# A change to a kernel

A Trainium2 kernel in Tile for eight cores. Each change is traced through the code before it is run; then its result is given, and at the end why.

## The inputs

From the reference program:

~~~python
D_MODEL = 1024
BATCH = 1
SEQ = 256
DEPTH = 1
DEC_BATCH = 1
DEC_SEQ = 2048
PAST_LEN = 128
D_MIX = D_MODEL
N_MIXERS = 4
D_BRANCH = D_MIX // N_MIXERS
N_GROUPS = 4
D_GROUP = D_BRANCH // N_GROUPS
POOL_WINDOWS = (2, 4, 8, 16)
CHUNK = 128
GRID_W = 64
NA_KH_MAX = 8
NA_KW = 16
N_IN_SLICES = 11
D_IN = N_IN_SLICES * D_BRANCH
RMS_EPS = 1e-6
LN_EPS = 1e-5
kernel_name = "hybrid_parallel_group_encoder"
_first_inputs = setup_float32
_narrow_inputs = setup_float32
_drawn_inputs = setup_float32
def setup_float32(seed: int = 0) -> dict:
    key = jax.random.key(0)
    ks = jax.random.split(key, 17)
    f32 = jnp.float32
    n = lambda k, s: jax.random.normal(k, s, f32)
    return {
        "x_prompt": n(ks[0], (BATCH, SEQ, D_MODEL)),
        "x_sample": n(ks[1], (DEC_BATCH, DEC_SEQ, D_MODEL)),
        "c_prompt": n(ks[2], (BATCH, D_MODEL)),
        "c_sample": n(ks[3], (DEC_BATCH, D_MODEL)),
        "norm_g": 1.0 + 0.02 * n(ks[4], (DEPTH, D_MODEL)),
        "w_ada": n(ks[5], (DEPTH, D_MODEL, 3 * D_MODEL)) * (0.5 * D_MODEL ** -0.5),
        "b_ada": 0.02 * n(ks[6], (DEPTH, 3 * D_MODEL)),
        "w_in": n(ks[7], (DEPTH, D_MODEL, D_IN)) * D_MODEL ** -0.5,
        "w_out": n(ks[8], (DEPTH, D_MIX, D_MODEL)) * D_MIX ** -0.5,
        "pool_w": n(ks[9], (DEPTH, N_GROUPS, D_GROUP, D_GROUP)) * D_GROUP ** -0.5,
        "pool_scale": 1.0 + 0.02 * n(ks[10], (DEPTH, D_BRANCH)),
        "sgu_norm_g": 1.0 + 0.02 * n(ks[11], (DEPTH, D_BRANCH)),
        "sgu_w": n(ks[12], (DEPTH, N_GROUPS, CHUNK, CHUNK)) * CHUNK ** -0.5,
        "sgu_b": 1.0 + 0.02 * n(ks[13], (DEPTH, N_GROUPS, CHUNK)),
        "fnet_w": n(ks[14], (DEPTH, N_GROUPS, D_GROUP, D_GROUP)) * D_GROUP ** -0.5,
        "na_rpb": 0.1 * n(ks[15], (DEPTH, N_GROUPS, 2 * NA_KH_MAX - 1, 2 * NA_KW - 1)),
        "final_norm_g": 1.0 + 0.02 * n(ks[16], (D_MODEL,)),
    }
def setup_float32(seed=0):
    import zlib
    import numpy as np
    out = dict(_first_inputs(seed))
    spreads = {}
    factors = {'norm_g': 8.0,
     'b_ada': 4.513,
     'pool_scale': 8.0,
     'sgu_norm_g': 8.0,
     'sgu_b': 8.0,
     'na_rpb': 8.0,
     'final_norm_g': 2.864}
    for name, (base, spread) in spreads.items():
        noise = np.random.default_rng([zlib.crc32(name.encode()), seed]).standard_normal(out[name].shape)
        drawn = base * np.exp(spread * noise) if base else spread * noise
        out[name] = __import__('jax').numpy.asarray(drawn.astype(out[name].dtype))
    for name, factor in factors.items():
        out[name] = (out[name] * factor).astype(out[name].dtype)
    return out
def setup_float32(seed=0):
    out = dict(_narrow_inputs(seed))
    wider = {'pool_scale': 4.62,
     'sgu_norm_g': 6.08,
     'sgu_b': 6.27,
     'na_rpb': 7.51,
     'final_norm_g': 3.37}
    for name, times in wider.items():
        mean = out[name].mean()
        out[name] = (mean + times * (out[name] - mean)).astype(out[name].dtype)
    return out
def setup_float32(seed=0):
    import zlib
    import numpy as np
    out = dict(_drawn_inputs(seed))
    spreads = {}
    factors = {}
    for name, (base, spread) in spreads.items():
        noise = np.random.default_rng([zlib.crc32(name.encode()), seed]).standard_normal(out[name].shape)
        drawn = base * np.exp(spread * noise) if base else spread * noise
        out[name] = __import__('jax').numpy.asarray(drawn.astype(out[name].dtype))
    for name, factor in factors.items():
        out[name] = (out[name] * factor).astype(out[name].dtype)
    return out
def setup_inputs():
    return {k: jnp.asarray(v).astype(jnp.bfloat16) for k, v in setup_float32(0).items()}
~~~

## The kernel

This version passes the check below.

~~~python
import numpy as np
import ml_dtypes
from concourse import mybir
import concourse.bass as bass
from concourse.libnrt import PhysicalAddress, get_dma_mask_from_physical, logical_to_physical_core_id
BF = mybir.dt.bfloat16
F32 = mybir.dt.float32
AF = mybir.ActivationFunctionType
ALU = mybir.AluOpType
AX = ("core_a", "core_b", "hbm")
G8 = [list(range(8))]
NEG = -1.0e30
def input_shard_spec():
    return {"w_ada": (None, None, AX), "b_ada": (None, AX)}
def _bf(a):
    return np.ascontiguousarray(np.asarray(a, dtype=np.float64).astype(np.float32)).astype(ml_dtypes.bfloat16)
def _tables():
    t = {}
    t["ident"] = _bf(np.eye(128))
    p = np.arange(128)[:, None, None]
    lt = np.arange(8)[None, :, None]
    l = lt * 128 + p
    par, m = np.meshgrid(np.arange(2), np.arange(128), indexing="ij")
    ct = np.zeros((8, 128, 8, 2, 256))
    for i in range(8):
        k = (256 * i + 2 * m + par).reshape(-1)[None, None, :]
        ang = 2 * np.pi * ((l * k) % 2048) / 2048
        ct[i, :, :, 0] = np.cos(ang)
        ct[i, :, :, 1] = np.sin(ang)
    t["dft"] = _bf(ct)
    pt = np.zeros((8, 128, 2, 2, 32))
    l2 = np.arange(2)[None, :, None] * 128 + np.arange(128)[:, None, None]
    for i in range(8):
        k = (32 * i + np.arange(32))[None, None, :]
        ang = 2 * np.pi * ((l2 * k) % 256) / 256
        pt[i, :, :, 0] = np.cos(ang)
        pt[i, :, :, 1] = np.sin(ang)
    c = np.arange(64)
    C = np.cos(2 * np.pi * np.outer(c, c) / 64)
    Sn = -np.sin(2 * np.pi * np.outer(c, c) / 64)
    bd = np.zeros((128, 2, 128))
    for h in range(2):
        bd[64 * h:64 * h + 64, 0, 64 * h:64 * h + 64] = C
        bd[64 * h:64 * h + 64, 1, 64 * h:64 * h + 64] = Sn
    hm = np.ones((8, 128, 32))
    hm[0, :, 0:8] = 0
    hm[7, :, 8:16] = 0
    hm[0, :, 16:24] = 0
    hm[7, :, 24:32] = 0
    ic = np.zeros((8, 128, 2, 288))
    for i in range(8):
        for g, w in enumerate((2, 4, 8, 16)):
            for L, n, o in ((2048, 256, 0), (256, 32, 256)):
                tt = n * i + np.arange(n)
                lo = np.clip(tt - w // 2, 0, L)
                hi = np.clip(tt - w // 2 + w, 0, L)
                ic[i, 64 * (g % 2):64 * (g % 2) + 64, g // 2, o:o + n] = 1.0 / (hi - lo)
    cm = np.zeros((128, 2, 40))
    for half in range(2):
        cc = 32 * half + 31 - np.arange(32)
        cst = np.clip(cc - 8, 0, 48)
        kc = np.arange(64)
        ok = (kc[None] >= cst[:, None]) & (kc[None] < cst[:, None] + 16)
        mm = np.where(ok, 0.0, NEG)
        cm[:, half] = np.tile(mm[:, (0 if half == 0 else 24):(40 if half == 0 else 64)], (4, 1))
    sel = np.zeros((8, 128, 4))
    sel[:, :, 1] = 1
    sel[:, :, 3] = 1
    sel[0, :, 0], sel[0, :, 1] = 1, 0
    sel[7, :, 2], sel[7, :, 3] = 1, 0
    rep = lambda a: np.broadcast_to(a.reshape(1, 128, -1), (8, 128, a.size // 128))
    t["blob"] = _bf(np.concatenate([hm, sel, rep(cm), rep(bd), ic.reshape(8, 128, -1), pt.reshape(8, 128, -1)], axis=2))
    return t
def kernel(tc, ins, outs):
    nc = tc.nc
    T = {k: nc.inline_tensor(v, name="tab_" + k) for k, v in _tables().items()}
    POOLE = [mybir.EngineType.Pool]
    def popc(m):
        return bin(m).count("1")
    def phys(arm, rank):
        base = arm.logical - arm.logical % 8
        return PhysicalAddress.from_phys(
            logical_to_physical_core_id(base + rank, arm.pa.node_id, trn_type="TRN2"), arm.pa.node_id)
    def send(cc, arm, d, dst, src, sem, local=None):
        t = phys(arm, d)
        m = get_dma_mask_from_physical(arm.pa.phys, t.phys)
        cc.remote_dma(dst, src, remote_sem=sem, pid=t.pnc, routing_id=t.rid, dma_engine_mask=m, local_sem=local)
        return popc(m)
    def expect(arm, plan):
        r = arm.logical % 8
        return sum(popc(get_dma_mask_from_physical(phys(arm, s).phys, arm.pa.phys))
                   for s in range(8) for e in plan(s) if e[0] == r)
    import contextlib
    es = contextlib.ExitStack()
    with es:
        es.enter_context(tc.manual_schedule())
        sb = es.enter_context(tc.sbuf_pool(name="sb", bufs=1))
        wk = es.enter_context(tc.sbuf_pool(name="wk", bufs=2))
        ps = es.enter_context(tc.psum_pool(name="ps", bufs=8))
        def S(name, shape, dt=BF):
            return sb.tile(shape, dt, name=name)
        def P(shape, dt=F32, name="pb"):
            return ps.tile(shape, dt, name=name, tag="bank")
        xe = S("xe", [128, 2, 8, 256])
        wada = xe[:].rearrange("p a b c -> p (a b c)")[:, 0:3072].rearrange("p (k c) -> p k c", k=8)
        cvec = S("cvec", [128, 2, 8])
        xt = S("xt", [128, 3, 1024])
        bada = S("bada", [1, 384])
        wsrc = ins["w_ada"][0].rearrange("(p k) c -> p k c", k=8)
        ident = S("ident", [128, 128])
        rows = S("rows", [12, 128])
        ones = S("ones", [1, 2])
        ssq = S("ssq", [128, 3], F32)
        mhalf = S("mhalf", [128, 1], F32)
        zz = S("zz", [1, 128])
        dmy = S("dmy", [1, 2])
        cth = S("cth", [128, 2, 8])
        csil = S("csil", [128, 2, 8])
        bdw = S("bdw", [128, 2, 2, 128])
        qbd = S("qbd", [128, 2, 9, 4, 32])
        pbias = S("pbias", [128, 4, 64])
        pbufs = [S("pb%d" % i, [128, 8, 64]) for i in range(4)]
        for tl, v in [(ones, 1.0), (mhalf, -0.5), (ssq, 1.0), (zz, 0.0), (qbd, 0.0), (bdw, 0.0), (pbias, NEG)] + [(pb, 0.0) for pb in pbufs]:
            nc.vector.memset(tl[:], v)
        nc.sync.dma_start(out=ident[:], in_=T["ident"][:, :])
        for h in range(2):
            nc.sync.dma_start(out=wada[:, 4 * h:4 * h + 4], in_=wsrc[:, 4 * h:4 * h + 4])
        nc.gpsimd.dma_start(out=cvec[:, 0, :], in_=ins["c_sample"][0].rearrange("(p k) -> p k", k=8))
        nc.gpsimd.dma_start(out=cvec[:, 1, :], in_=ins["c_prompt"][0].rearrange("(p k) -> p k", k=8))
        pidA = nc.scalar.partition_id()
        for t in range(2):
            nc.scalar.dma_start(out=xt[:, t, :], in_=ins["x_sample"][0, bass.ds(pidA * 256 + 128 * t, 128), :])
        nc.scalar.dma_start(out=xt[0:32, 2, :], in_=ins["x_prompt"][0, bass.ds(pidA * 32, 32), :])
        nc.scalar.dma_start(out=xt[32:40, 2, :], in_=ins["x_prompt"][0, bass.ds((pidA * 32 + 248) % 256, 8), :])
        pidP = nc.gpsimd.partition_id()
        nc.gpsimd.dma_start(out=xt[40:48, 2, :], in_=ins["x_prompt"][0, bass.ds((pidP * 32 + 32) % 256, 8), :])
        nc.gpsimd.dma_start(out=xt[48:56, 2, :], in_=ins["x_sample"][0, bass.ds((pidP * 256 + 2040) % 2048, 8), :])
        nc.gpsimd.dma_start(out=xt[56:64, 2, :], in_=ins["x_sample"][0, bass.ds((pidP * 256 + 256) % 2048, 8), :])
        nc.scalar.activation(out=dmy[:], in_=ones[:], func=AF.Gelu_apprx_tanh)
        nc.scalar.activation(out=cth[:], in_=cvec[:], func=AF.Tanh, scale=0.5)
        nc.vector.scalar_tensor_tensor(out=csil[:], in0=cth[:], scalar=1.0, in1=cvec[:], op0=ALU.add, op1=ALU.mult)
        nc.vector.tensor_scalar(out=csil[:], in0=csil[:], scalar1=0.5, scalar2=None, op0=ALU.mult)
        nc.sync.dma_start(out=bada[:], in_=ins["b_ada"][:, :])
        nc.sync.dma_start(out=rows[0:8], in_=ins["norm_g"][0].rearrange("(k p) -> k p", p=128))
        winb = S("winb", [128, 4, 8, 256])
        A_IN, A_G, B_U, B_V, B_G, C_IN, C_G, D_Q, D_K, D_V, D_G = range(11)
        ORDER = (D_V, D_K, C_IN, B_V, D_Q, A_IN, B_U, D_G, B_G, A_G, C_G)
        win = {s: winb[:, i % 4] for i, s in enumerate(ORDER)}
        def load_win(s):
            nc.sync.dma_start(out=win[s], in_=ins["w_in"][0][:, s * 256:(s + 1) * 256].rearrange("(k p) c -> p k c", p=128))
        load_win(D_V)
        nc.sync.dma_start(out=rows[8:10], in_=ins["pool_scale"][0].rearrange("(k p) -> k p", p=128))
        nc.sync.dma_start(out=rows[10:12], in_=ins["sgu_norm_g"][0].rearrange("(k p) -> k p", p=128))
        scr = nc.dram_tensor("rpb_scr", [1, 2048], BF)
        nc.gpsimd.dma_start(out=scr[0:1, 64:1924], in_=ins["na_rpb"].rearrange("o h a b -> o (h a b)"))
        pad = scr[0:1, 0:1]
        nc.gpsimd.dma_start(out=bass.AP(tensor=pad.tensor, offset=pad.offset, ap=[[2048, 1], [1924, 2], [1, 64]]), in_=zz[0:1, :].rearrange("o (a b) -> o a b", a=2))
        blob = S("blob", [128, 1076])
        pidS = nc.sync.partition_id()
        nc.sync.dma_start(out=blob[:], in_=T["blob"][bass.ds(pidS, 1)].rearrange("o p c -> (o p) c"))
        hmask = blob[:, 0:32]
        cmask = blob[:, 36:116].rearrange("p (h c) -> p h c", h=2)
        cs64 = blob[:, 116:372].rearrange("p (f c) -> p f c", f=2)
        icnt = blob[:, 372:948].rearrange("p (a c) -> p a c", a=2)
        dftp = blob[:, 948:1076].rearrange("p (l f c) -> p l f c", l=2, f=2)
        sel = S("sel", [128, 4], F32)
        btab = S("btab", [128, 2, 15, 40])
        rtab = S("rtab", [128, 15, 48])
        mod_s = S("mod_s", [128, 3, 2], F32)
        modl = S("modl", [128, 8, 6], F32)
        landx = S("landx", [128, 8, 512])
        vE = S("vE", [128, 6, 256])
        kT = [S("kT%d" % ct, [128, 12, 64]) for ct in range(2)]
        landkp = S("landkp", [128, 8, 64])
        landpp = S("landpp", [128, 2, 768])
        kp = S("kp", [128, 2, 32])
        gx = S("gx", [128, 2, 256])
        pp = S("pp", [32, 3, 256])
        halo = [ap for tl in (kT[0], kT[1]) for ap in (tl[:, 0:4, :], tl[:, 8:12, :])] + [vE[:, 0:2, :], vE[:, 4:6, :]]
        def plan_m(r):
            return [((r + j) % 8, modl[:, r, :], mod_s[:].rearrange("p t i -> p (t i)")) for j in range(8)]
        def plan_kv(r):
            out = []
            for d in range(8):
                prv = d - 1 if d else 1
                nxt = d + 1 if d < 7 else 6
                for src_rank, s0 in ((prv, 0), (nxt, 8)):
                    if src_rank == r:
                        for ct in range(2):
                            out.append((d, kT[ct][:, s0:s0 + 4, :], kT[ct][:, 4:8, :]))
                        out.append((d, vE[:, s0 // 2:s0 // 2 + 2, :], vE[:, 2:4, :]))
            for j in range(8):
                out.append(((r + j) % 8, landkp[:, r, :], kp[:].rearrange("p a b -> p (a b)")))
            return out
        def plan_x(r):
            return [((r + j) % 8, landx[:, r, :], gx[:].rearrange("p t c -> p (t c)")) for j in range(8)]
        def plan_p(r):
            return [((r + j) % 8, landpp[32 * (r % 4):32 * (r % 4) + 32, r // 4, :], pp[:].rearrange("p a b -> p (a b)")) for j in range(8)]
        ces = es.enter_context(contextlib.ExitStack())
        coll = ces.enter_context(tc.collective(replica_groups=G8, shared_outs=[modl[:], landx[:], landkp[:], landpp[:]] + halo, sems=5))
        def exchange(plan, sem, acq):
            for arm in tc.SwitchCoreId(POOLE, n=128):
                r = arm.logical % 8
                sent[arm.logical] = sent.get(arm.logical, 0) + sum(send(coll, arm, d, dst, src, sem, coll.sems[4]) for d, dst, src in plan(r))
                coll.wait_inc(sem, expect(arm, plan), acquire=acq)
        mps = P([128, 3, 2])
        for t in range(3):
            for k in range(8):
                nc.tensor.matmul(mps[:, t, :], wada[:, k, t * 128:(t + 1) * 128], csil[:, :, k], start=(k == 0), stop=False)
            nc.tensor.matmul(mps[:, t, :], bada[0:1, t * 128:(t + 1) * 128], ones[:], start=False, stop=True)
        junk = S("junk", [128, 1024])
        junk2 = S("junk2", [128, 1024])
        rstd = S("rstd", [128, 3], F32)
        xn = S("xn", [128, 3, 1024])
        NTOK = (128, 128, 64)
        cps = P([128, 16], BF)
        nc.tensor.transpose(cps[:, 0:8], rows[0:8], ident[0:8, 0:8])
        cols = S("cols", [128, 16], F32)
        def rstd_a(t):
            nc.vector.tensor_scalar(out=rstd[:, t:t + 1], in0=ssq[:, t:t + 1], scalar1=1.0 / 1024, scalar2=1e-6, op0=ALU.mult, op1=ALU.add)
        def rstd_b(t):
            nc.gpsimd.tensor_tensor(out=rstd[:, t:t + 1], in0=rstd[:, t:t + 1], in1=mhalf[:], op=ALU.pow)
        def f_xn(t):
            n = NTOK[t]
            nc.vector.tensor_scalar(out=xn[0:n, t], in0=xt[0:n, t], scalar1=rstd[0:n, t:t + 1], scalar2=None, op0=ALU.mult)
        nc.scalar.activation(out=junk[:], in_=xt[:, 1], func=AF.Square, accum_out=ssq[:, 1:2])
        nc.vector.tensor_tensor_reduce(out=junk2[:], in0=xt[:, 0], in1=xt[:, 0], scale=1.0, scalar=0.0, op0=ALU.mult, op1=ALU.add, accum_out=ssq[:, 0:1])
        nc.scalar.activation(out=junk[0:64], in_=xt[0:64, 2], func=AF.Square, accum_out=ssq[0:64, 2:3])
        nc.vector.tensor_copy(out=mod_s[:], in_=mps[:])
        rstd_a(0)
        for s in ORDER[1:4]:
            nc.vector.tensor_copy(out=win[s][0:1, 0, 0:1], in_=mod_s[0:1, 2, 0:1])
            load_win(s)
        sent = {}
        exchange(plan_m, coll.sems[0], [modl[:]])
        modv = modl[:].rearrange("p r (t i) -> p (r t) i", i=2)
        warm = P([128, 512])
        tpA = [P([128, 4, 256], BF), P([128, 4, 256], BF)]
        tpB = P([128, 8, 64], BF)
        rstd_a(1)
        for t in range(2):
            rstd_b(t)
            f_xn(t)
        nc.vector.tensor_copy(out=cols[:, 0:8], in_=cps[:, 0:8])
        rstd_a(2)
        rstd_b(2)
        def f_tp(t):
            n = NTOK[t]
            for k in range(8):
                dst = tpA[k // 4][:, k % 4, t * 128:(t + 1) * 128] if t < 2 else tpB[:, k, :]
                nc.tensor.transpose(dst, xn[0:n, t, k * 128:(k + 1) * 128], ident[0:n, 0:n])
        f_tp(0)
        f_tp(1)
        for i in range(2):
            nc.tensor.matmul(warm[:], ident[:], qbd[:].rearrange("p a b c d -> p (a b c d)")[:, 0:512], start=True, stop=True)
        for h in range(4):
            src = scr[0:1, 0:1]
            src = bass.AP(tensor=src.tensor, offset=src.offset + 64 - 24 + 465 * h, ap=[[1, 32], [31, 15], [1, 48]])
            nc.scalar.dma_start(out=rtab[32 * h:32 * h + 32], in_=src)
        amul = S("amul", [128, 8, 2], F32)
        nc.vector.scalar_tensor_tensor(out=amul[:], in0=modv[:, 8:16, :], scalar=1.0,
                                       in1=cols[:, 0:8].rearrange("p (k o) -> p k o", o=1).broadcast_to([128, 8, 2]),
                                       op0=ALU.add, op1=ALU.mult)
        hT = S("hT", [128, 8, 320])
        sguw = S("sguw", [128, 4, 128])
        bB = S("bB", [128, 2, 128])
        for k in (0, 4, 1, 5, 2, 6, 3, 7):
            if k == 2:
                f_xn(2)
                f_tp(2)
            src = tpA[k // 4][:, k % 4, :]
            if k < 4:
                nc.vector.tensor_scalar(out=hT[:, k, 0:256], in0=src, scalar1=amul[:, k, 0:1], scalar2=modv[:, k, 0:1], op0=ALU.mult, op1=ALU.add)
            else:
                nc.scalar.activation(out=hT[:, k, 0:256], in_=src, func=AF.Identity, scale=amul[:, k, 0:1], bias=modv[:, k, 0:1])
        for lo, hi, idx in ((256, 304, 1), (304, 320, 0)):
            n = hi - lo
            nc.vector.tensor_tensor(out=hT[:, :, lo:hi], in0=tpB[:, :, lo - 256:hi - 256], in1=amul[:, :, idx:idx + 1].broadcast_to([128, 8, n]), op=ALU.mult)
            nc.vector.tensor_tensor(out=hT[:, :, lo:hi], in0=hT[:, :, lo:hi], in1=modv[:, 0:8, idx:idx + 1].broadcast_to([128, 8, n]), op=ALU.add)
        gb = S("gb", [128, 8, 2])
        nc.vector.tensor_scalar(out=gb[:], in0=modv[:, 16:24, :], scalar1=0.5, scalar2=None, op0=ALU.mult)
        bias = S("bias", [128, 4, 2, 8, 40])
        def proj_ch(s, ct, n=288):
            p_ = P([128, 512])
            for k in range(8):
                nc.tensor.matmul(p_[:, 0:n], win[s][:, k, ct * 128:(ct + 1) * 128], hT[:, k, 0:n], start=(k == 0), stop=(k == 7))
            return p_
        def proj_tok(s, t):
            p_ = P([128, 512])
            for k in range(8):
                nc.tensor.matmul(p_[:, 0:256], hT[:, k, t * 128:t * 128 + 128], win[s][:, k, :], start=(k == 0), stop=(k == 7))
            return p_
        prm = P([128, 3, 2, 32])
        def proj_prm(i, s):
            for ct in range(2):
                for k in range(8):
                    nc.tensor.matmul(prm[:, i, ct, :], win[s][:, k, ct * 128:(ct + 1) * 128], hT[:, k, 256:288], start=(k == 0), stop=(k == 7))
        for t in range(2):
            p_ = proj_tok(D_V, t)
            nc.scalar.copy(out=vE[:, 2 + t, :], in_=p_[:, 0:256])
        proj_prm(1, D_V)
        load_win(D_Q)
        for ct in range(2):
            p_ = proj_ch(D_K, ct)
            nc.scalar.copy(out=kT[ct][:, 4:8, :].rearrange("p s c -> p (s c)"), in_=p_[:, 0:256])
            nc.vector.tensor_copy(out=kp[:, ct, :], in_=p_[:, 256:288])
        exchange(plan_kv, coll.sems[1], halo + [landkp[:]])
        load_win(A_IN)
        gBt = S("gBt", [128, 1024])
        gB = gBt[:]
        for hf in range(2):
            gps = P([128, 512])
            for k in range(4):
                nc.tensor.matmul(gps[:, k * 128:(k + 1) * 128], gb[:, 4 * hf + k, 0:1].broadcast_to([128, 128]), ident[:], start=True, stop=True)
            nc.scalar.copy(out=gB[:, hf * 512:(hf + 1) * 512], in_=gps[:])
        wout = S("wout", [128, 8, 1024])
        dft = S("dft", [128, 8, 2, 256])
        fng = S("fng", [128, 1024])
        dsrc = T["dft"][bass.ds(pidS, 1)].rearrange("o p a b c -> (o p) a b c")
        def load_wout(i):
            nc.sync.dma_start(out=wout[:, 2 * i:2 * i + 2], in_=ins["w_out"][0].rearrange("(k p) c -> p k c", p=128)[:, 2 * i:2 * i + 2])
        nc.vector.tensor_copy(out=sel[:], in_=blob[:, 32:36])
        for half in range(2):
            nc.vector.tensor_tensor(out=btab[:, half], in0=rtab[:, :, 8 - 8 * half:48 - 8 * half], in1=cmask[:, half:half + 1, :].broadcast_to([128, 15, 40]), op=ALU.add)
        def f_bias(a):
            nc.vector.tensor_copy(out=bias[:, a], in_=btab[:, :, 3:11, :])
            for lo, hi, d0, c0 in ((0, 4 - a, 11, 0), (8 - a, 8, 3 - a, 2)):
                if hi <= lo:
                    continue
                v = bias[:, a, :, lo:hi, :]
                nc.vector.tensor_scalar(out=v, in0=v, scalar1=sel[:, c0 + 1:c0 + 2], scalar2=None, op0=ALU.mult)
                for half in range(2):
                    nc.vector.scalar_tensor_tensor(out=bias[:, a, half, lo:hi, :], in0=btab[:, half, d0:d0 + hi - lo, :], scalar=sel[:, c0:c0 + 1], in1=bias[:, a, half, lo:hi, :], op0=ALU.mult, op1=ALU.add)
        f_bias(0)
        f_bias(1)
        for t in range(2):
            p_ = proj_tok(C_IN, t)
            nc.scalar.copy(out=gx[:, t, :], in_=p_[:, 0:256])
        exchange(plan_x, coll.sems[2], [landx[:]])
        nc.gpsimd.tensor_copy(out=pbias[:, :, bass.ds((pidP % 2) * 24, 40)], in_=btab[:, bass.ds(pidP % 2, 1), bass.ds(7 - pidP // 2, 4), :].rearrange("p o r c -> p (o r) c"))
        proj_prm(0, C_IN)
        load_win(B_U)
        gv = S("gv", [128, 3, 256], F32)
        for t in range(2):
            p_ = proj_tok(B_V, t)
            nc.scalar.activation(out=gv[:, t], in_=p_[:, 0:256], func=AF.Gelu_apprx_tanh)
        proj_prm(2, B_V)
        load_win(D_G)
        load_wout(0)
        prs = S("prs", [128, 3, 2, 32])
        nc.vector.tensor_copy(out=prs[:], in_=prm[:])
        def f_dq(ct):
            p_ = proj_ch(D_Q, ct)
            for hh in range(2):
                sl = slice(64 * hh, 64 * hh + 64)
                src = p_[sl, 0:288].rearrange("p (t q) -> p t q", q=32)[:, :, ::-1]
                if hh:
                    nc.scalar.mul(out=qbd[sl, ct, :, 2 * ct + hh, :], in_=src, mul=0.125)
                else:
                    nc.vector.tensor_scalar(out=qbd[sl, ct, :, 2 * ct + hh, :], in0=src, scalar1=0.125, scalar2=None, op0=ALU.mult)
        f_dq(0)
        prt = P([32, 3, 2, 128], BF)
        for i in range(3):
            for ct in range(2):
                nc.tensor.transpose(prt[:, i, ct, :], prs[:, i, ct, :], ident[:])
        nc.scalar.activation(out=gv[0:32, 2], in_=prt[:, 2].rearrange("p a b -> p (a b)"), func=AF.Gelu_apprx_tanh)
        nc.vector.tensor_copy(out=pp[:, 0:2, :].rearrange("p a b -> p (a b)"), in_=prt[:, 0:2].rearrange("p a b c -> p (a b c)"))
        vnt = S("vnt", [128, 2, 256])
        mv = S("mv", [128, 3, 2], F32)
        nc.vector.memset(mv[:], 1.0)
        lrs = S("lrs", [128, 3], F32)
        for t in range(3):
            n = 128 if t < 2 else 32
            st = wk.tile([128, 6], F32, name="st")
            nc.vector.bn_stats(out=st[0:n], in_=gv[0:n, t])
            nc.vector.bn_aggr(out=mv[0:n, t], in_=st[0:n])
        nc.vector.tensor_scalar(out=lrs[:], in0=mv[:, :, 1], scalar1=1e-5, scalar2=None, op0=ALU.add)
        nc.gpsimd.tensor_tensor(out=lrs[:], in0=lrs[:], in1=mhalf[:].broadcast_to([128, 3]), op=ALU.pow)
        f_dq(1)
        for t in (2, 0, 1):
            n = 128 if t < 2 else 32
            dst = vnt[:, t, :] if t < 2 else pp[:, 2, :]
            nc.vector.tensor_scalar(out=dst, in0=gv[0:n, t], scalar1=mv[0:n, t, 0:1], scalar2=lrs[0:n, t:t + 1], op0=ALU.subtract, op1=ALU.mult)
        exchange(plan_p, coll.sems[3], [landpp[:]])
        vO = S("vO", [128, 5, 256])
        nc.gpsimd.dma_start(out=vO[0:64], in_=vE[64:128, 0:5, :])
        nc.gpsimd.dma_start(out=vO[64:128], in_=vE[0:64, 1:6, :])
        load_win(B_G)
        nc.sync.dma_start(out=sguw[:], in_=ins["sgu_w"][0].rearrange("h p q -> p h q"))
        abuf = S("abuf", [128, 2, 272])
        abufp = S("abufp", [128, 2, 48])
        for ct in range(2):
            p_ = proj_ch(A_IN, ct, 320)
            nc.scalar.copy(out=abuf[:, ct, 8:264], in_=p_[:, 0:256])
            nc.scalar.copy(out=abufp[:, ct, 8:40], in_=p_[:, 256:288])
            nc.vector.tensor_tensor(out=abufp[:, ct, 0:8], in0=p_[:, 288:296], in1=hmask[:, 0:8], op=ALU.mult)
            nc.vector.tensor_tensor(out=abufp[:, ct, 40:48], in0=p_[:, 296:304], in1=hmask[:, 8:16], op=ALU.mult)
            nc.vector.tensor_tensor(out=abuf[:, ct, 0:8], in0=p_[:, 304:312], in1=hmask[:, 16:24], op=ALU.mult)
            nc.vector.tensor_tensor(out=abuf[:, ct, 264:272], in0=p_[:, 312:320], in1=hmask[:, 24:32], op=ALU.mult)
        load_win(A_G)
        for which, nm in ((0, "pool_w"), (1, "fnet_w")):
            for h in range(2):
                nc.sync.dma_start(out=bdw[64 * h:64 * h + 64, which, :, 64 * h:64 * h + 64],
                                  in_=ins[nm][0].rearrange("(ct h) c d -> h c ct d", h=2)[h])
        for h in range(2):
            srcb = ins["sgu_b"][0, h:h + 1, :]
            nc.sync.dma_start(out=bB[64 * h:64 * h + 64], in_=bass.AP(tensor=srcb.tensor, offset=srcb.offset, ap=[[0, 64], [256, 2], [1, 128]]))
        load_wout(1)
        xpT = S("xpT", [128, 8, 32])
        xpp = P([128, 8, 32], BF)
        for k in range(8):
            nc.tensor.transpose(xpp[:, k, :], xt[0:32, 2, k * 128:(k + 1) * 128], ident[0:32, 0:32])
        nc.scalar.copy(out=xpT[:], in_=xpp[:])
        cps2 = P([128, 16], BF)
        nc.tensor.transpose(cps2[:, 0:12], rows[:], ident[0:12, 0:12])
        nc.vector.tensor_copy(out=cols[:, 8:12], in_=cps2[:, 8:12])
        pscale = cols[:, 8:10]
        f_bias(2)
        sgug = cols[:, 10:12]
        pl = S("pl", [128, 2, 288])
        g_ = nc.gpsimd
        for buf, n, o in ((abuf, 256, 0), (abufp, 32, 256)):
            W = n + 16
            s2 = wk.tile([128, 2, 272], BF, name="s2")
            s4 = wk.tile([128, 2, 272], BF, name="s4")
            s8 = wk.tile([128, 272], BF, name="s8")
            s16 = wk.tile([128, 272], BF, name="s16")
            g_.tensor_tensor(out=s2[:, :, 1:W], in0=buf[:, :, 0:W - 1], in1=buf[:, :, 1:W], op=ALU.add)
            g_.tensor_tensor(out=s4[:, :, 2:W - 1], in0=s2[:, :, 1:W - 2], in1=s2[:, :, 3:W], op=ALU.add)
            g_.tensor_tensor(out=s8[:, 4:W - 3], in0=s4[:, 1, 2:W - 5], in1=s4[:, 1, 6:W - 1], op=ALU.add)
            g_.tensor_tensor(out=s16[:, 8:W - 8], in0=s8[:, 4:W - 12], in1=s8[:, 12:W - 4], op=ALU.add)
            for src, sl, ct in ((s2[0:64, 0], slice(0, 64), 0), (s4[64:128, 0], slice(64, 128), 0), (s8[0:64], slice(0, 64), 1), (s16[64:128], slice(64, 128), 1)):
                g_.tensor_tensor(out=pl[sl, ct, o:o + n], in0=src[:, 8:8 + n], in1=icnt[sl, ct, o:o + n], op=ALU.mult)
            g_.tensor_tensor(out=pl[:, :, o:o + n], in0=pl[:, :, o:o + n], in1=buf[:, :, 8:8 + n], op=ALU.subtract)
        wos = S("wos", [128, 8, 1024])
        for k in range(4):
            g_.tensor_tensor(out=wos[:, k, :], in0=wout[:, k, :], in1=gB, op=ALU.mult)
        def f_wos(k):
            nc.vector.tensor_tensor(out=wos[:, k, :], in0=wout[:, k, :], in1=gB, op=ALU.mult)
        yT = S("yT", [128, 8, 288])
        u = S("u", [128, 2, 288])
        sg = {nm: S("sg_" + nm, [128, 2, 288]) for nm in "abcd"}
        def f_bu(ct):
            p_ = proj_ch(B_U, ct)
            return lambda: nc.scalar.activation(out=u[:, ct, :], in_=p_[:, 0:288], func=AF.Gelu_apprx_tanh)
        def f_gate(s, nm, ct):
            p_ = proj_ch(s, ct)
            def fin_():
                th = wk.tile([128, 288], BF, name="th")
                nc.scalar.activation(out=th[:], in_=p_[:, 0:288], func=AF.Tanh, scale=0.5)
                nc.vector.scalar_tensor_tensor(out=sg[nm][:, ct, :], in0=th[:], scalar=1.0, in1=p_[:, 0:288], op0=ALU.add, op1=ALU.mult)
                if nm == "b" and ct == 1:
                    nc.vector.tensor_tensor(out=u[:], in0=u[:], in1=sg["b"][:], op=ALU.mult)
            return fin_
        for ct in range(2):
            f_bu(ct)()
        load_win(C_G)
        for i in range(2):
            nc.sync.dma_start(out=dft[:, 4 * i:4 * i + 4], in_=dsrc[:, 4 * i:4 * i + 4])
        load_wout(2)
        load_wout(3)
        for k in range(4, 7):
            g_.tensor_tensor(out=wos[:, k, :], in0=wout[:, k, :], in1=gB, op=ALU.mult)
        nc.sync.dma_start(out=fng[:], in_=ins["final_norm_g"][:].rearrange("(o d) -> o d", o=1).broadcast_to([128, 1024]))
        fill = [lambda ct=ct, s=s, nm=nm: f_gate(s, nm, ct) for s, nm in ((D_G, "d"), (B_G, "b"), (A_G, "a"), (C_G, "c")) for ct in range(2)]
        ppb = S("ppb", [128, 4, 64])
        tiles = [None] + [(a, half) for a in range(4) for half in range(2)]
        st_ = {}
        opst = {}
        def att_scores(j):
            if tiles[j] is None:
                s_ps = P([128, 4, 64])
                for ct in range(2):
                    nc.tensor.matmul(s_ps[:], qbd[:, ct, 8].rearrange("p h q -> p (h q)"), landkp[:, :, ct * 32:ct * 32 + 32], start=(ct == 0), stop=(ct == 1))
                bb, W, pb = pbias[:], 256, ppb[:]
            else:
                a, half = tiles[j]
                kc0 = 24 * half
                s_ps = P([128, 8, 40])
                for ct in range(2):
                    nc.tensor.matmul(s_ps[:], qbd[:, ct, 2 * a + half].rearrange("p h q -> p (h q)"), kT[ct][:, a:a + 8, kc0:kc0 + 40], start=(ct == 0), stop=(ct == 1))
                bb, W, pb = bias[:, a, half], 320, pbufs[half * 2 + a % 2][:, :, kc0:kc0 + 40]
            st_[j] = (s_ps, bb, W, pb)
        def att_softmax(j):
            s_ps, bb, W, pb = st_[j]
            sc = wk.tile([128, 320], F32, name="sc")
            nm_ = wk.tile([128, 1], F32, name="nm_")
            fl = lambda ap: ap.rearrange("p r c -> p (r c)")
            nc.vector.tensor_tensor_reduce(out=sc[:, 0:W], in0=fl(s_ps[:]), in1=fl(bb), scale=-1.0, scalar=3.0e38, op0=ALU.add, op1=ALU.min, accum_out=nm_[:])
            sm = wk.tile([128, 1], F32, name="sm")
            nc.scalar.activation(out=pb, in_=sc[:, 0:W].rearrange("p (r c) -> p r c", c=W // (8 if W == 320 else 4)), func=AF.Exp, scale=-1.0, bias=nm_[:], accum_out=sm[:])
            st_[j] = sm
        def att_diag(j):
            sm = st_[j]
            nc.vector.reciprocal(out=sm[:], in_=sm[:])
            dg = wk.tile([128, 128], BF, name="dg")
            nc.vector.tensor_scalar(out=dg[:], in0=ident[:], scalar1=sm[:], scalar2=None, op0=ALU.mult)
            st_[j] = dg
        def att_tr(j):
            dg = st_[j]
            nb = 2 if tiles[j] is None else 4
            if tiles[j] is None:
                pb = ppb
            else:
                a, half = tiles[j]
                pb = pbufs[half * 2 + a % 2]
            pt = P([128, 4, 128])
            for b in range(nb):
                nc.tensor.matmul(pt[:, b, :], pb[:, 2 * b:2 * b + 2, :].rearrange("p r c -> p (r c)"), dg[:], start=True, stop=True)
            pts = wk.tile([128, 4, 128], BF, name="pts")
            nc.scalar.copy(out=pts[:, 0:nb], in_=pt[:, 0:nb])
            st_[j] = pts
        def att_pv(j):
            pts = st_[j]
            if tiles[j] is None:
                ops = P([128, 2, 64])
                for ct in range(2):
                    for b in range(2):
                        nc.tensor.matmul(ops[:, ct, :], landpp[:, b, 256 + ct * 128:384 + ct * 128], pts[:, b, ct * 64:ct * 64 + 64], start=(b == 0), stop=(b == 1))
                for hh in range(2):
                    sl = slice(64 * hh, 64 * hh + 64)
                    nc.vector.tensor_tensor(out=yT[sl, 6:8, 256:288], in0=ops[sl, :, 32 * hh:32 * hh + 32][:, :, ::-1], in1=sg["d"][sl, :, 256:288], op=ALU.mult)
                return
            a, half = tiles[j]
            if half == 0:
                opst[a] = P([128, 2, 2, 64])
            ops = opst[a]
            vv = vE if a % 2 == 0 else vO
            for ct in range(2):
                for b in range(4):
                    nc.tensor.matmul(ops[:, ct, half, :], vv[:, a // 2 + b, ct * 128:(ct + 1) * 128], pts[:, b, ct * 64:ct * 64 + 64], start=(b == 0), stop=(b == 3))
            if a == 3:
                for hh in range(2):
                    sl = slice(64 * hh, 64 * hh + 64)
                    ds = slice(a * 64 + 32 * half, a * 64 + 32 * half + 32)
                    nc.vector.tensor_tensor(out=yT[sl, 6:8, ds], in0=ops[sl, :, half, 32 * hh:32 * hh + 32][:, :, ::-1], in1=sg["d"][sl, :, ds], op=ALU.mult)
            elif half == 1:
                for hh in range(2):
                    sl = slice(64 * hh, 64 * hh + 64)
                    nc.vector.tensor_tensor(out=yT[sl, 6:8, a * 64:a * 64 + 64].rearrange("p c (h q) -> p c h q", q=32), in0=ops[sl, :, :, 32 * hh:32 * hh + 32][:, :, :, ::-1], in1=sg["d"][sl, :, a * 64:a * 64 + 64].rearrange("p c (h q) -> p c h q", q=32), op=ALU.mult)
        lx = landx[:].rearrange("p r (t c) -> p (r t) c", t=2)
        cw = S("cw", [128, 2, 2, 128])
        sc_s = float(1.0 / np.sqrt(2048.0 * 64.0))
        sc_p = float(1.0 / np.sqrt(256.0 * 64.0))
        pq = S("pq", [128, 2, 2, 288])
        def f_fold(i):
            nc.vector.tensor_tensor(out=xe[:, i], in0=lx[:, 0:8, :], in1=lx[:, 8:16, :], op=ALU.subtract if i else ALU.add)
        def f_cw():
            cwps = P([128, 2, 2, 128])
            for f in range(2):
                for ct in range(2):
                    nc.tensor.matmul(cwps[:, f, ct, :], cs64[:, f, :], bdw[:, 1, ct, :], start=True, stop=True)
            nc.scalar.copy(out=cw[:], in_=cwps[:])
        def f_dft(ct, f):
            p_ = P([128, 512])
            for par in range(2):
                for lt in range(8):
                    nc.tensor.matmul(p_[:, par * 128:(par + 1) * 128], xe[:, par, lt, ct * 128:(ct + 1) * 128], dft[:, lt, f, par * 128:(par + 1) * 128], start=(lt == 0), stop=(lt == 7))
            for lt in range(2):
                nc.tensor.matmul(p_[:, 256:288], landpp[:, lt, ct * 128:(ct + 1) * 128], dftp[:, lt, f, :], start=(lt == 0), stop=(lt == 1))
            def fin_():
                nc.scalar.mul(out=pq[:, f, ct, 0:256], in_=p_[:, 0:256], mul=sc_s)
                nc.scalar.mul(out=pq[:, f, ct, 256:288], in_=p_[:, 256:288], mul=sc_p)
            return fin_
        pidV = nc.vector.partition_id()
        swT = S("swT", [128, 4, 128])
        swTp = S("swTp", [128, 4, 32])
        bBp = S("bBp", [128, 2, 32])
        landvn = S("landvn", [128, 256])
        def f_sgu0():
            swps = P([128, 4, 128], BF)
            for h in range(4):
                nc.tensor.transpose(swps[:, h, :], sguw[:, h, :], ident[:])
            nc.scalar.copy(out=swT[:], in_=swps[:])
            nc.vector.tensor_copy(out=swTp[:], in_=swT[:, :, bass.ds((pidV % 4) * 32, 32)])
            nc.vector.tensor_copy(out=bBp[:], in_=bB[:, :, bass.ds((pidV % 4) * 32, 32)])
            nc.vector.tensor_copy(out=landvn[:], in_=landpp[:, bass.ds(pidV // 4, 1), 512:768].rearrange("p o c -> p (o c)"))
        def f_sgu(ct):
            p_ = P([128, 2, 256])
            q_ = P([128, 64])
            for t in range(2):
                nc.tensor.matmul(p_[:, t, :], vnt[:, t, ct * 128:(ct + 1) * 128], swT[:, 2 * ct:2 * ct + 2, :], start=True, stop=True)
            nc.tensor.matmul(q_[:], landvn[:, ct * 128:(ct + 1) * 128], swTp[:, 2 * ct:2 * ct + 2, :], start=True, stop=True)
            def fin_():
                for hh in range(2):
                    sl = slice(64 * hh, 64 * hh + 64)
                    nc.vector.scalar_tensor_tensor(out=yT[sl, 2 + ct, 0:256].rearrange("p (t q) -> p t q", t=2), in0=p_[sl, :, hh * 128:hh * 128 + 128], scalar=sgug[sl, ct:ct + 1], in1=bB[sl, ct:ct + 1, :].broadcast_to([64, 2, 128]), op0=ALU.mult, op1=ALU.add)
                    nc.vector.scalar_tensor_tensor(out=yT[sl, 2 + ct, 256:288], in0=q_[sl, hh * 32:hh * 32 + 32], scalar=sgug[sl, ct:ct + 1], in1=bBp[sl, ct, :], op0=ALU.mult, op1=ALU.add)
                nc.vector.tensor_tensor(out=yT[:, 2 + ct, :], in0=yT[:, 2 + ct, :], in1=u[:, ct, :], op=ALU.mult)
            return fin_
        def f_poolproj():
            for ct in range(2):
                p_ = P([128, 512])
                nc.tensor.matmul(p_[:, 0:288], bdw[:, 0, ct, :], pl[:, ct, :], start=True, stop=True)
                nc.vector.scalar_tensor_tensor(out=yT[:, ct, :], in0=p_[:, 0:288], scalar=pscale[:, ct:ct + 1], in1=sg["a"][:, ct, :], op0=ALU.mult, op1=ALU.mult)
        def f_fz():
            for ct in range(2):
                p_ = P([128, 512])
                for f in range(2):
                    nc.tensor.matmul(p_[:, 0:288], cw[:, f, ct, :], pq[:, f, ct, :], start=(f == 0), stop=(f == 1))
                nc.vector.tensor_tensor(out=yT[:, 4 + ct, 0:256].rearrange("p (m r) -> p r m", r=2), in0=p_[:, 0:256].rearrange("p (r m) -> p r m", r=2), in1=sg["c"][:, ct, 0:256].rearrange("p (m r) -> p r m", r=2), op=ALU.mult)
                nc.vector.tensor_tensor(out=yT[:, 4 + ct, 256:288], in0=p_[:, 256:288], in1=sg["c"][:, ct, 256:288], op=ALU.mult)
        fin0 = winb[:].rearrange("p a b c -> p (a b c)").rearrange("p (r d) -> p r d", r=8)
        finA = xe[:].rearrange("p a b c -> p (a b c)").rearrange("p (r d) -> p r d", r=4)
        finB = dft[:].rearrange("p a b c -> p (a b c)").rearrange("p (r d) -> p r d", r=4)
        def fin(t, rows, r0, r1):
            if t == 0:
                return fin0[rows, r0:r1, :]
            return finA[rows, r0:r1, :] if r0 < 4 else finB[rows, r0 - 4:r1 - 4, :]
        finp = hT[:].rearrange("p a b -> p (a b)")[:, 0:2048].rearrange("p (t d) -> p t d", t=2)
        fo = [fin0[:, 0, :], finA[:, 0, :], xn[:, 2]]
        LEFT, RIGHT, FULL = slice(0, 512), slice(512, 1024), slice(0, 1024)
        KO = (0, 1, 2, 3, 4, 5, 6, 7)
        nfs = [0]
        def new_fs():
            nfs[0] += 1
            return S("fs%d" % nfs[0], [128, 4], F32)
        def sq_act(fs, c, src, rows):
            nc.scalar.activation(out=junk[rows, c * 512:(c + 1) * 512], in_=src[rows], func=AF.Square, scale=1.0 / 32, accum_out=fs[rows, c:c + 1])
        def norm_p(fs, rows):
            nc.vector.tensor_scalar(out=fs[rows, 2:3], in0=fs[rows, 0:1], scalar1=fs[rows, 1:2], scalar2=1e-6, op0=ALU.add, op1=ALU.add)
            nc.gpsimd.tensor_tensor(out=fs[rows, 3:4], in0=fs[rows, 2:3], in1=mhalf[rows], op=ALU.pow)
        def norm_b(fs, t, halves, rows, cc_=(0, 1)):
            for c in cc_:
                cs = slice(c * 512, (c + 1) * 512)
                nc.vector.scalar_tensor_tensor(out=fo[t][rows, cs], in0=halves[c][rows], scalar=fs[rows, 3:4], in1=fng[rows, cs], op0=ALU.mult, op1=ALU.mult)
        halves = [[], []]
        def f_out(t, c, k0, k1, rows=None):
            cs = slice(c * 512, (c + 1) * 512)
            if k0 == 0:
                halves[t].append(P([128, 512])[:])
                nc.tensor.matmul(halves[t][c], ident[:], xt[:, t, cs], start=True, stop=False)
            r = rows or slice(0, 128)
            for k in range(k0, k1):
                nc.tensor.matmul(halves[t][c][r], yT[:, k, t * 128 + r.start:t * 128 + r.stop], wos[:, k, cs], start=False, stop=(k == 7))
        pst = {}
        def f_po():
            po = P([128, 8, 32])
            for j in range(8):
                for q, k in enumerate(KO):
                    nc.tensor.matmul(po[:, j, :], wout[:, k, j * 128:(j + 1) * 128], yT[:, k, 256:288], start=(q == 0), stop=(q == 7))
            rp = S("rp", [128, 8, 32], F32)
            rpb = S("rpb", [128, 8, 32])
            def fin_():
                nc.vector.tensor_tensor(out=rp[:], in0=po[:], in1=gb[:, :, 1:2].broadcast_to([128, 8, 32]), op=ALU.mult)
                nc.vector.tensor_tensor(out=rpb[:], in0=rp[:], in1=xpT[:], op=ALU.add)
            pst["rpb"] = rpb
            return fin_
        def f_po2():
            pot = P([32, 8, 128], BF)
            for j in range(8):
                nc.tensor.transpose(pot[:, j, :], pst["rpb"][:, j, :], ident[:])
            potf = pot[:].rearrange("p a b -> p (a b)")
            pst["pot"] = [potf[:, 0:512], potf[:, 512:1024]]
        def close_first():
            for arm in tc.SwitchCoreId(POOLE, n=128):
                coll.wait_inc(coll.sems[4], sent[arm.logical], acquire_for_writing=[mod_s[:], kp[:], gx[:], pp[:], kT[0][:, 4:8, :], kT[1][:, 4:8, :], vE[:, 2:4, :]], block_collective=True)
            ces.close()
        F = lambda fn, *x: (lambda: fn(*x))
        fl = lambda i: fill[i]
        slots = {
            0: [fl(0), fl(1), fl(2)],
            1: [fl(3), fl(4), f_sgu0],
            2: [fl(5), fl(6), F(f_sgu, 0)],
            3: [fl(7), F(f_dft, 0, 0), F(f_sgu, 1)],
            4: [F(f_dft, 0, 1), F(f_dft, 1, 0), f_cw],
        }
        dve_extra = {0: [F(f_fold, 0)], 1: [F(f_fold, 1)], 2: [F(f_bias, 3)], 4: [F(f_wos, 7)]}
        run = lambda f: f() if f else None
        e3 = None
        for j in range(5):
            f1, f2, f3 = slots[j]
            if j:
                att_tr(j - 1)
            att_scores(j)
            att_softmax(j)
            e1 = run(f1)
            if j:
                att_pv(j - 1)
            e2 = run(f2)
            att_diag(j)
            run(e3)
            run(e1)
            for f in dve_extra.get(j, []):
                f()
            run(e2)
            e3 = run(f3)
        run(e3)
        f_poolproj()
        AL, LO, HI, PR = slice(0, 128), slice(0, 96), slice(96, 128), slice(0, 32)
        PIECES = [(0, AL, LEFT), (0, AL, RIGHT), (1, LO, FULL), (1, HI, FULL)]
        def send_out(piece):
            t, rows, cols = PIECES[piece]
            for arm in tc.SwitchCoreId(POOLE, n=128):
                r = arm.logical % 8
                if r:
                    send(cc, arm, 0, fin(t, rows, r, r + 1)[:, 0, cols], fo[t][rows, cols], cc.sems[1 + 4 * piece + r // 2])
        att_tr(4)
        att_scores(5)
        att_softmax(5)
        e = f_dft(1, 1)
        att_pv(4)
        att_diag(5)
        e()
        close_first()
        cc = es.enter_context(tc.collective(replica_groups=G8, shared_outs=[finp, fin0, finA, finB], sems=17))
        f_out(0, 0, 0, 4)
        f_fz()
        att_tr(5)
        att_scores(6)
        att_softmax(6)
        f_out(0, 0, 4, 8)
        fs0 = new_fs()
        att_pv(5)
        sq_act(fs0, 0, halves[0][0], AL)
        att_diag(6)
        po_fin = f_po()
        f_out(0, 1, 0, 8)
        po_fin()
        sq_act(fs0, 1, halves[0][1], AL)
        norm_p(fs0, AL)
        att_tr(6)
        att_scores(7)
        att_softmax(7)
        norm_b(fs0, 0, halves[0], AL, (0,))
        send_out(0)
        f_po2()
        att_diag(7)
        norm_b(fs0, 0, halves[0], AL, (1,))
        send_out(1)
        fs2 = new_fs()
        for c in range(2):
            sq_act(fs2, c, pst["pot"][c], PR)
        att_pv(6)
        norm_p(fs2, PR)
        f_out(1, 0, 0, 6)
        att_tr(7)
        att_scores(8)
        att_softmax(8)
        f_out(1, 1, 0, 3)
        norm_b(fs2, 2, pst["pot"], PR)
        for arm in tc.SwitchCoreId(POOLE, n=128):
            r = arm.logical % 8
            send(cc, arm, 0, finp[32 * (r % 4):32 * (r % 4) + 32, r // 4, :], fo[2][PR, :], cc.sems[0])
        att_pv(7)
        f_out(1, 1, 3, 6)
        att_diag(8)
        f_out(1, 0, 6, 8, LO)
        att_tr(8)
        f_out(1, 1, 6, 8, LO)
        fsA, fsB = new_fs(), new_fs()
        nc.scalar.copy(out=junk2[LO, LEFT], in_=halves[1][0][LO])
        nc.vector.tensor_copy(out=junk2[LO, RIGHT], in_=halves[1][1][LO])
        nc.scalar.activation(out=junk[LO, LEFT], in_=junk2[LO, LEFT], func=AF.Square, scale=1.0 / 32, accum_out=fsA[LO, 0:1])
        nc.vector.tensor_tensor_reduce(out=junk[LO, RIGHT], in0=junk2[LO, RIGHT], in1=junk2[LO, RIGHT], scale=1.0 / 1024, scalar=0.0, op0=ALU.mult, op1=ALU.add, accum_out=fsA[LO, 1:2])
        att_pv(8)
        norm_p(fsA, LO)
        f_out(1, 0, 6, 8, HI)
        f_out(1, 1, 6, 8, HI)
        for c in range(2):
            sq_act(fsB, c, halves[1][c], HI)
        nc.vector.tensor_scalar(out=junk2[LO], in0=junk2[LO], scalar1=fsA[LO, 3:4], scalar2=None, op0=ALU.mult)
        nc.vector.tensor_tensor(out=fo[1][LO], in0=junk2[LO], in1=fng[LO], op=ALU.mult)
        send_out(2)
        norm_p(fsB, HI)
        nc.scalar.mul(out=junk2[HI, RIGHT], in_=halves[1][1][HI], mul=fsB[HI, 3:4])
        nc.vector.scalar_tensor_tensor(out=fo[1][HI, LEFT], in0=halves[1][0][HI], scalar=fsB[HI, 3:4], in1=fng[HI, LEFT], op0=ALU.mult, op1=ALU.mult)
        nc.vector.tensor_tensor(out=fo[1][HI, RIGHT], in0=junk2[HI, RIGHT], in1=fng[HI, RIGHT], op=ALU.mult)
        send_out(3)
        for arm in tc.SwitchCoreId(POOLE, n=128):
            if arm.logical % 8 == 0:
                pc = lambda s_: popc(get_dma_mask_from_physical(phys(arm, s_).phys, arm.pa.phys))
                cc.wait_inc(cc.sems[0], sum(pc(s_) for s_ in range(8)), acquire=[finp])
                for i, (t, rows, cols) in enumerate(PIECES):
                    for g in range(4):
                        rs = [r for r in (2 * g, 2 * g + 1) if r]
                        cc.wait_inc(cc.sems[1 + 4 * i + g], sum(pc(r) for r in rs), acquire=[fin(t, rows, rs[0], rs[-1] + 1)[:, :, cols]])
        osrc = outs[1][0].rearrange("(r t p) d -> t p r d", r=8, t=2)
        for i, (t, rows, cols) in enumerate(PIECES):
            for g in (0, 2, 3, 1):
                nc.sync.dma_start(cond=(pidS < 1), out=osrc[t, rows, 2 * g:2 * g + 2, cols], in_=fin(t, rows, 2 * g, 2 * g + 2)[:, :, cols])
            if i == 1:
                nc.sync.dma_start(cond=(pidS < 1), out=outs[0][0].rearrange("(t p) d -> p t d", p=128), in_=finp)
~~~

## The check

Each version is built for the chip and then run in the instruction-level simulator with its race detector on. The run must end, and the outputs must be finite and agree with the reference within bounds. A version can fail by a data race, a semaphore race, a deadlock, NaN or inf, wrong values, a read of memory that it has not written, or a refusal by the build. The simulator fills memory that was never written with NaN and refuses most reads of bytes that still belong to an earlier tile. Tile gives a tile its slot at its first write; tiles of one tag take their slots in the order in which the code first writes them, while other ready work may be reordered; a deadlock over slots is found when the kernel is built.

## Change 1, to the kernel above

~~~diff
--- before.py
+++ after.py
@@ -689,12 +689,13 @@
         f_poolproj()
         AL, LO, HI, PR = slice(0, 128), slice(0, 96), slice(96, 128), slice(0, 32)
         PIECES = [(0, AL, LEFT), (0, AL, RIGHT), (1, LO, FULL), (1, HI, FULL)]
+        out_sent = {}
         def send_out(piece):
             t, rows, cols = PIECES[piece]
             for arm in tc.SwitchCoreId(POOLE, n=128):
                 r = arm.logical % 8
                 if r:
-                    send(cc, arm, 0, fin(t, rows, r, r + 1)[:, 0, cols], fo[t][rows, cols], cc.sems[1 + 4 * piece + r // 2])
+                    out_sent[arm.logical] = out_sent.get(arm.logical, 0) + send(cc, arm, 0, fin(t, rows, r, r + 1)[:, 0, cols], fo[t][rows, cols], cc.sems[1 + 4 * piece + r // 2], cc.sems[17])
         att_tr(4)
         att_scores(5)
         att_softmax(5)
@@ -703,7 +704,7 @@
         att_diag(5)
         e()
         close_first()
-        cc = es.enter_context(tc.collective(replica_groups=G8, shared_outs=[finp, fin0, finA, finB], sems=17))
+        cc = es.enter_context(tc.collective(replica_groups=G8, shared_outs=[finp, fin0, finA, finB], sems=18))
         f_out(0, 0, 0, 4)
         f_fz()
         att_tr(5)
@@ -741,7 +742,7 @@
         norm_b(fs2, 2, pst["pot"], PR)
         for arm in tc.SwitchCoreId(POOLE, n=128):
             r = arm.logical % 8
-            send(cc, arm, 0, finp[32 * (r % 4):32 * (r % 4) + 32, r // 4, :], fo[2][PR, :], cc.sems[0])
+            out_sent[arm.logical] = out_sent.get(arm.logical, 0) + send(cc, arm, 0, finp[32 * (r % 4):32 * (r % 4) + 32, r // 4, :], fo[2][PR, :], cc.sems[0], cc.sems[17])
         att_pv(7)
         f_out(1, 1, 3, 6)
         att_diag(8)
@@ -768,6 +769,7 @@
         nc.vector.tensor_tensor(out=fo[1][HI, RIGHT], in0=junk2[HI, RIGHT], in1=fng[HI, RIGHT], op=ALU.mult)
         send_out(3)
         for arm in tc.SwitchCoreId(POOLE, n=128):
+            cc.wait_inc(cc.sems[17], out_sent[arm.logical], acquire_for_writing=[fo[2][PR, :]] + ([fo[0], fo[1]] if arm.logical % 8 else []))
             if arm.logical % 8 == 0:
                 pc = lambda s_: popc(get_dma_mask_from_physical(phys(arm, s_).phys, arm.pa.phys))
                 cc.wait_inc(cc.sems[0], sum(pc(s_) for s_ in range(8)), acquire=[finp])
~~~

### Trace

1. Hunks in order.
 - `send_out` now passes a second semaphore argument `cc.sems[17]` as `local` and adds the return value to `out_sent`. It touches the four output pieces read from `fo[0]` and `fo[1]`.
 - The second collective goes from `sems=17` to `sems=18`.
 - The prompt send of `fo[2][PR, :]` gets the same local semaphore and count.
 - In the last switch every arm runs a wait on `cc.sems[17]` with `acquire_for_writing`, ahead of core 0's arrival waits.
 No tile, PSUM bank, pool tag or shape changes.

2. Is index 17 free and in range? Piece semaphores are `1 + 4 * piece + r // 2`. Piece 0, r=1 gives 1; piece 1, r=4 gives 7; piece 3, r=7 gives 1+12+3 = 16. The prompt uses 0. So 0 to 16 were taken and 17 is new; `sems=18` makes it legal. `cc` is bound after `def send_out`, but the first call, `send_out(0)`, follows the `cc =` line, so the closure resolves.

3. Does the count match the increments? `send` returns `popc(m)` of the mask it gives to `remote_dma`. The first collective takes the same return value into `sent` and waits for it on `coll.sems[4]`, self-sends included, because `plan_m` starts at j=0. With m the number of engines of one send, core 1 collects m after piece 0, 2m after piece 1, 3m after the prompt, 4m after piece 2 and 5m after piece 3. Core 7 does likewise. Core 0 skips `if r` four times and has only its prompt self-send, m.

4. Does every arm have its key? Core 0 never enters `send_out`'s body, so its key could have been missing. The prompt send has no `if r`, so `out_sent[0]`, `out_sent[8]` and the rest exist for all 128 arms. Closed there.

5. Can the wait be met by a subset of the sends? The five sends of a core share one semaphore, and an intermediate value would not tell which one landed; the Trainium skill's DMA page warns of this for partial thresholds. Here the threshold is the sum of all sends, no other line of the kernel passes `cc.sems[17]`, and no send follows the wait. Only the full set reaches it.

6. Can the new wait hang? On core 3 the Pool queue issues four pieces and the prompt, then waits for their completion. The destination is core 0's `finA`, `fin0`, `finB` or `finp`; the printed code makes no send wait for an action of core 0 after the collective opens. On core 0 the wait covers its own send, issued earlier on the same queue. The arrival waits come after. No cycle.

7. Does the acquired list cover what was sent, and only that? Piece 0 and piece 1 together are `fo[0]`, all 128 partitions, columns 0 to 1023. Piece 2 is `fo[1]` partitions 0 to 95 and piece 3 is 96 to 127. `fo[2][PR, :]` is the prompt source. On core 0 only the last applies, and the list is cut accordingly.

8. `fo[0]` is `fin0[:, 0, :]`, inside `shared_outs`. Could a remote write land there? Senders use slot r ≥ 1 for `fin0`. For t=1, r in 1 to 3 uses `finA` slots 1 to 3, and r ≥ 4 uses `finB`. Slot 0 of `fin0` and `finA` is never a destination.

9. Then the output copies: `fin(t, rows, 0, 2)` reads slot 0 on core 0, written by `norm_b` and, for t=1, by the closing vector instructions. The acquire of `fo` is only in the arms with `arm.logical % 8` nonzero, so could core 0's copy lose its order after the vector writes? The acquire itself follows those writes, and the copies follow the switch in program order on the tracked regions. Whether the wait on the vector engine sits at the switch entry or inside an arm is not in the printed lines. The Trainium skill does not say. A race would need a wait taken in an arm core 0 skips to be credited to core 0. This stays the open risk; conditional blocks are scheduled as one unit, which favours order.

10. Values: no data or destination changes. No later instruction writes `fo`, so the acquire releases nothing that gets overwritten.

11. Weighing: counts, index, keys and progress close. The riskiest new access is core 0's read of slot 0 after an acquire in other arms; the switch as a discrete unit is what supports it, without proving it. The forecast is a pass, with a data race on slot 0 the main alternative.

Verdict before the run: it passes the check (chance of passing: 75 in 100).

### Result

The version passed the check.

## Why change 1 passed

A near version deadlocked:

~~~text
concourse.bass_interp.DeadlockException: Deadlock detected!
 Core 2 deadlocked waiting for Sem97 (barrier_Pool_Activation_PE_DVE_SP_release), sem=0 is_ge 1 in instruction I-12380
 Core 2 deadlocked waiting for Sem97 (barrier_Pool_Activation_PE_DVE_SP_release), sem=0 is_ge 1 in instruction I-12378
~~~

From that version to this one:

~~~diff
--- before.py
+++ after.py
@@ -696,5 +696,5 @@
                 r = arm.logical % 8
                 if r:
-                    out_sent[r] = out_sent.get(r, 0) + send(cc, arm, 0, fin(t, rows, r, r + 1)[:, 0, cols], fo[t][rows, cols], cc.sems[1 + 4 * piece + r // 2], cc.sems[17])
+                    out_sent[arm.logical] = out_sent.get(arm.logical, 0) + send(cc, arm, 0, fin(t, rows, r, r + 1)[:, 0, cols], fo[t][rows, cols], cc.sems[1 + 4 * piece + r // 2], cc.sems[17])
         att_tr(4)
         att_scores(5)
@@ -743,5 +743,5 @@
         for arm in tc.SwitchCoreId(POOLE, n=128):
             r = arm.logical % 8
-            out_sent[r] = out_sent.get(r, 0) + send(cc, arm, 0, finp[32 * (r % 4):32 * (r % 4) + 32, r // 4, :], fo[2][PR, :], cc.sems[0], cc.sems[17])
+            out_sent[arm.logical] = out_sent.get(arm.logical, 0) + send(cc, arm, 0, finp[32 * (r % 4):32 * (r % 4) + 32, r // 4, :], fo[2][PR, :], cc.sems[0], cc.sems[17])
         att_pv(7)
         f_out(1, 1, 3, 6)
@@ -770,5 +770,5 @@
         send_out(3)
         for arm in tc.SwitchCoreId(POOLE, n=128):
-            cc.wait_inc(cc.sems[17], out_sent[arm.logical % 8], acquire_for_writing=[fo[2][PR, :]] + ([fo[0], fo[1]] if arm.logical % 8 else []))
+            cc.wait_inc(cc.sems[17], out_sent[arm.logical], acquire_for_writing=[fo[2][PR, :]] + ([fo[0], fo[1]] if arm.logical % 8 else []))
             if arm.logical % 8 == 0:
                 pc = lambda s_: popc(get_dma_mask_from_physical(phys(arm, s_).phys, arm.pa.phys))
~~~

The easiest place to break was the bookkeeping key. `tc.SwitchCoreId(POOLE, n=128)` traces 128 arms, and `r = arm.logical % 8` takes each value in 16 of them, though one core executes only one arm.

Here `out_sent[arm.logical]` keeps each arm apart. An arm with nonzero `r` makes four piece sends and one prompt send; an arm with `r` equal to 0 makes only the prompt send. Each passes `cc.sems[17]` as local semaphore and adds its own `popc(m)`, so the announced total is what that arm's sends deliver. The first collective counts the same way in `sent[arm.logical]`.

The near version used `out_sent[r]` in both sending lines and `out_sent[arm.logical % 8]` in the wait. Each total then gathered the sends of 16 arms: for `r` equal to 2, 80 sends announced against 5 executed.

Settled tool facts decide the rest: `cc.wait_inc` without `block_collective=True` only declares a count, and every announced count is waited for at the end of a kernel. No later line writes the acquired `fo` buffers, so no later write waits for the excess. The message shows core 2 held at a barrier release at 0; likely an engine never arrived because it awaited the unreachable count. The message does not name semaphore 17.

On a chip. No chip run of this version is shown, and a pass in the simulator leaves that open.

The trace in hindsight. The forecast was right. Steps 3 and 4 decided it, matching sends to counts and noting a key "for all 128 arms"; neither asked what a shared key would add up to.

Step 1's "every arm runs a wait" and step 6's "then waits for their completion" are false: by the settled facts this `cc.wait_inc`, without `block_collective=True`, executes nothing there. Its count binds, among others, later writes of the list and the kernel's end.

Step 9's "could core 0's copy lose its order after the vector writes" rested on a guess about the builder. The new list is `acquire_for_writing`, which binds later writes only, and the output copies read `fo`; the declaration changes nothing for them. The pass settles that doubt for the check, so step 11's main alternative falls.

To carry over. When a semaphore total is accumulated while a core switch traces all its arms, check that the dictionary key is unique to the arm, so that the announced total counts only the sends one core executes.
